# A change to a kernel

A Trainium2 kernel in Tile. Each change is traced through the code before it is run; then its result is given, and at the end why.

## The inputs

From the reference program:

~~~python
D_MODEL = 1024
BATCH = 1
SEQ = 512
DEPTH = 1
SSM_GROUP = 16
SSM_WIDTH = D_MODEL // 2
SSM_GROUPS = SSM_WIDTH // SSM_GROUP
SSM_STATE = 64
CONV_WIDTH = D_MODEL
CONV_K = 3
D_FF = 4 * D_MODEL
NORM_EPS = 1e-6
DT_MIN = 1e-3
DT_MAX = 1e-1
SPLIT_SIZES = (SSM_WIDTH, CONV_WIDTH, CONV_WIDTH, CONV_WIDTH, D_MODEL, D_MODEL)
IN_COLS = sum(SPLIT_SIZES)
SPLIT_POINTS = tuple(int(v) for v in np.cumsum(SPLIT_SIZES)[:-1])
CTX_LEN = 256
GRID_W = 64
MIX_W = D_MODEL
F_W = MIX_W // 2
F_GROUPS = 4
F_GROUP_W = F_W // F_GROUPS
DN_W = MIX_W - F_W
DN_HEADS = 4
DK = DN_W // DN_HEADS
DV = DN_W // DN_HEADS
QK_W = DN_HEADS * DK
V_W = DN_HEADS * DV
CONV_CH = 2 * QK_W + V_W
W_IN = F_W + CONV_CH + V_W + 4 * DN_HEADS
CHUNK = 64
N_GROUPS = 4
EXPERTS_PER_GROUP = 8
N_EXPERTS = N_GROUPS * EXPERTS_PER_GROUP
TOP_K = 2
D_EXPERT = D_MODEL // 2
MOE_BLOCK = 128
EPS = 1e-6
_drawn_inputs = setup_inputs
def setup_inputs(seed=0):
    out = dict(first_inputs(seed))
    for name, value in second_inputs(seed + 1).items():
        if name != "x":
            out[name + "_2"] = value
    return out
def setup_inputs(seed=0):
    import zlib
    import numpy as np
    out = dict(_drawn_inputs(seed))
    spreads = {}
    factors = {'lam_re': 64.0,
     'lam_im': 30.208,
     'log_dt': 28.752,
     'ssm_b_re': 39.779,
     'ssm_b_im': 31.544,
     'ssm_c_re': 38.712,
     'ssm_c_im': 40.552,
     'conv_b': 4.546,
     'norm_mlp_g': 2.725,
     'ctx_2': 5.347,
     'c_ctx_2': 8.0,
     'b_mod_2': 4.131,
     'norm1_g_2': 7.313,
     'onorm_g_2': 8.0,
     'norm2_g_2': 4.418,
     'b_group_2': 8.0,
     'b_router_2': 25.938,
     'final_g_2': 8.456}
    for name, (base, spread) in spreads.items():
        noise = np.random.default_rng([zlib.crc32(name.encode()), seed]).standard_normal(out[name].shape)
        drawn = base * np.exp(spread * noise) if base else spread * noise
        out[name] = __import__('jax').numpy.asarray(drawn.astype(out[name].dtype))
    for name, factor in factors.items():
        out[name] = (out[name] * factor).astype(out[name].dtype)
    return out
~~~

## The kernel

This version passes the check below. Parts that the changes do not touch are left out, as marked.

~~~python
import math
import numpy as np
from contextlib import ExitStack
from functools import partial
import concourse.bass as bass
from concourse import mybir
F32 = mybir.dt.float32
F32R = mybir.dt.float32r
BF16 = mybir.dt.bfloat16
I32 = mybir.dt.int32
AF = mybir.ActivationFunctionType
ALU = mybir.AluOpType
PSUM = bass.MemoryType.PSUM
P = 128
D = 1024
T = 512
KD = D // P
MAGIC = 1.5 * 2.0 ** 23
FILL = 1
NW = 15
NA = 5
# ... lines 22 to 27 left out
def consts_np():
    f32 = np.float32
    p = np.arange(P)
    q = p % 64
    j64 = np.arange(64)
    j32 = np.arange(32)
    parts = {}
    parts["ident"] = np.eye(P)
    same = (p[:, None] // 64) == (p[None, :] // 64)
    parts["triF"] = same & (p[:, None] <= p[None, :])
    parts["triB"] = same & (p[:, None] >= p[None, :])
    parts["same"] = same
    parts["triS"] = p[:, None] < p[None, :]
    parts["mS0"] = j64[None, :] < q[:, None]
    parts["mS1"] = j64[None, :] > q[:, None]
    parts["mI0"] = j64[None, :] >= q[:, None]
    parts["mI1"] = j64[None, :] <= q[:, None]
    odd = (p // 32) % 2
    parts["qm"] = np.stack([odd - 1.0, -1.0 * odd, 1.0 - odd, odd], 1)
    parts["pm"] = np.stack([(p // 16) % 2 == 0, (p // 16) % 2 == 1], 1)
# ... lines 48 to 53 stand in the diff
        cols += v.shape[1]
    out["c_pack"] = np.concatenate([v.astype(f32) for v in parts.values()], 1)
    def cs(num, den):
        a = 2 * np.pi * ((num % den).astype(np.float64)) / den
        return np.cos(a).astype(f32), np.sin(a).astype(f32)
    c, s = cs(p[:, None] * p[None, :], P)
    out["c_dft1"] = np.concatenate([c, s], 1)
    t = np.arange(256)
    d2 = np.zeros((P, 2, 2, 2, 256), f32)
    for par in range(2):
        c, s = cs(t[:, None] * (2 * t[None, :] + par), T)
        for tau in range(2):
            d2[:, tau, par, 0] = c[tau * P:(tau + 1) * P]
            d2[:, tau, par, 1] = -s[tau * P:(tau + 1) * P]
    out["c_dft2"] = d2.reshape(P, 2048)
    return out, off
CONSTS, COFF = consts_np()
class Kern:
    def __init__(self, tc, es, ins):
        self.tc, self.nc, self.es, self.ins = tc, tc.nc, es, ins
# ... lines 74 to 79 stand in the diff
    def pool(self, name, bufs=1, space=None, es=None, **kw):
        es = es or self.es
        if space is None:
            return es.enter_context(self.tc.tile_pool(name=name, bufs=bufs, **kw))
        return es.enter_context(self.tc.tile_pool(name=name, bufs=bufs, space=space, **kw))
# ... lines 85 to 115 left out
    def dense(self, w, aH, aL, consume, c0, ncols, r0=0, kt=8, fill=0, begun=()):
        m = 0
        for c in range(c0, c0 + ncols, 256):
            for H, L, *b in begun[m:] or self.weights(w, r0, kt, c, 256):
                ps = b[0] if b else self.pp.tile([P, T], F32, tag="acc", bufs=3, name=self.nm("acc"))
# ... lines 121 to 124 left out
    def split(self, src, H, L):
        self.nc.scalar.copy(H, src)
        self.nc.vector.tensor_sub(L, src, f(H))
    def rsqrt(self, out, v, w, q, scale, eps):
        V = self.nc.vector
        V.tensor_scalar(w, v, scale * 64 / 9, eps * 64 / 9, op0=ALU.mult, op1=ALU.add)
        V.tensor_scalar(out.bitcast(I32), w.bitcast(I32), -0.5, 1597463007.0, op0=ALU.mult, op1=ALU.add)
# ... lines 132 to 134 left out
        V.scalar_tensor_tensor(out, q, 5.0, out, op0=ALU.add, op1=ALU.mult)
        V.tensor_mul(q, out, out)
        V.scalar_tensor_tensor(q, q, -4.5 / 64, w, op0=ALU.mult, op1=ALU.mult)
        V.scalar_tensor_tensor(out, q, 1.5, out, op0=ALU.add, op1=ALU.mult)
# ... lines 139 to 142 left out
    def spread(self, ps, r, nt):
        nc = self.nc
        pt = self.pp.tile([P, T], F32, tag="tp", bufs=1, name=self.nm("tp"))
        nc.tensor.transpose(pt[:nt, :P], r, self.ident)
        rt = self.cp.tile([4, P], F32, tag="rt", bufs=2, name=self.nm("rt"))
        nc.vector.tensor_copy(rt[:nt], pt[:nt, :P])
        for t in range(nt):
            nc.tensor.matmul(ps[:, t * P:(t + 1) * P], self.ident[:nt, t:t + 1].broadcast_to([nt, P]), rt[:nt],
                             start=True, stop=True, skip_group_check=True)
    def small4(self, n=4):
        return [self.cp.tile([P, n], F32, tag=f"sm{n}{i}", bufs=2, name=self.nm("sm")) for i in range(3)]
    def exp_small(self, pool, out, x, shape, tag):
# ... lines 155 to 158 left out
        ki = pool.tile(shape, I32, tag=tag + "i", name=self.nm("ei"))
# ... lines 160 to 195 left out
    def vectors(self):
        nc, ins = self.nc, self.ins
        tes = ExitStack()
        tp = self.pool("setup", es=tes)
# ... lines 200 to 224 left out
        pt = self.pp.tile([P, T], F32, tag="tp", bufs=1, name=self.nm("tp"))
# ... lines 226 to 230 left out
        pt = self.pp.tile([P, T], F32, tag="tp", bufs=1, name=self.nm("tp"))
# ... lines 232 to 240 left out
            pt = self.pp.tile([P, T], F32, tag="acc", bufs=3, name=self.nm("acc"))
# ... lines 242 to 262 left out
    def s5_prep(self, kp, sp):
# ... lines 264 to 268 left out
        ldt, dt, mag, th, k, r, x2, s4, c4, tmp = (t(n) for n in
            ("ldt", "dt", "mag", "th", "kk", "rr", "x2", "s4", "c4", "tmp"))
        for g2 in range(2):
            src = ins["log_dt"][0].rearrange("(j g) -> g j", g=2)[g2:g2 + 1, :]
            nc.sync.dma_start(ldt[64 * g2:64 * g2 + 64, :], src.to_broadcast([64, 16]))
        V = nc.vector
# ... lines 275 to 279 left out
        V.tensor_scalar(k, k, MAGIC, None, op0=ALU.subtract)
# ... lines 281 to 287 left out
        V.tensor_scalar(q, r, 0.25, None, op0=ALU.mult)
# ... lines 289 to 293 left out
        V.scalar_tensor_tensor(s4, s4, 1.0, q, op0=ALU.add, op1=ALU.mult)
# ... lines 295 to 299 left out
        V.tensor_scalar(c4, c4, 1.0, None, op0=ALU.add)
# ... lines 301 to 330 left out
        V.tensor_tensor(fa, abB, f(ph).unsqueeze(2).broadcast_to(FS), op=ALU.mult)
        V.tensor_scalar(fb, fa, MAGIC, MAGIC, op0=ALU.add, op1=ALU.subtract)
        V.tensor_sub(fa, fa, fb)
        V.tensor_tensor(fb, abB, pl.unsqueeze(2).broadcast_to(FS), op=ALU.mult)
# ... lines 335 to 371 left out
    def s5(self, sp, u, zH, zL):
        nc = self.nc
        V, G = nc.vector, nc.gpsimd
        S = [P, T]
        def t(tag, bufs=1):
            return sp.tile(S, F32, tag=tag, bufs=bufs, name=self.nm(tag))
        st = {}
        for j in range(16):
# ... lines 380 to 405 left out
            zr, zi = m2, m4
# ... lines 407 to 433 left out
    def block1(self):
        nc, ins = self.nc, self.ins
        V, A = nc.vector, nc.scalar
        B = [P, KD, T]
# ... lines 438 to 463 left out
        cH = ap_.tile(B, F32R, tag="D", name="cH")
# ... lines 465 to 493 left out
        yb = a2.tile(B, F32, tag="F", name="yb")
        def take_yb(m, ps):
            A.copy(yb[:, m], ps)
        self.dense(ins["w_conv_out"][0], cH, cL, take_yb, 0, D, fill=1)
        def take_gc(m, ps):
            s = cv.tile([P, T], F32, tag="cg", bufs=3, name=self.nm("sg"))
            A.activation(s, ps, AF.Sigmoid, bias=b_in[:, 36 + m:37 + m])
            V.tensor_mul(yb[:, m], yb[:, m], s)
        self.dense(w_in, xH, xL, take_gc, 4608, D)
# ... lines 503 to 505 left out
        lp = tp = self.pool("late", es=aes)
        ya = lp.tile(B, F32, tag="G", name="ya")
        st = {}
        def take_gb(m, ps):
            s = tp.tile([P, T], F32, tag="sg", bufs=2, name=self.nm("sg"))
            A.activation(s, ps, AF.Sigmoid)
            st[m] = s
        self.fillers.append(self.mod((0, 1)))
# ... lines 514 to 518 left out
        mH = ap_.tile(B, F32R, tag="D", name="mH")
        mL = ap_.tile(B, F32R, tag="E", name="mL")
        def take_gs(m, ps):
            s = tp.tile([P, T], F32, tag="sg", bufs=2, name=self.nm("sg"))
            A.activation(s, ps, AF.Sigmoid, bias=b_in[:, 28 + m:29 + m])
            V.tensor_mul(s, s, ya[:, m])
            V.tensor_add(s, s, yb[:, m])
            self.split(s, mH[:, m], mL[:, m])
        self.dense(w_in, xH, xL, take_gs, 3584, D, fill=1)
# ... lines 528 to 531 left out
        self.hT = hT = hp.tile(B, F32, tag="hT", name="hT")
        self.sqa = hp.tile([P, T], F32, tag="sq", bufs=3, name="sqa")
        self.sqb = hp.tile([P, T], F32, tag="sq", bufs=3, name="sqb")
        self.to_cols(self.load_rows(ins["x"][0], "Z", a2), lambda k, pt: A.copy(hT[:, k], pt))
# ... lines 536 to 539 left out
        def take_h(m, ps):
            V.tensor_add(hT[:, m], ps, hT[:, m])
            A.activation(gH[:, m], hT[:, m], AF.Copy, scale=g[:, m:m + 1])
            V.scalar_tensor_tensor(gL[:, m], hT[:, m], g[:, m:m + 1], f(gH[:, m]), op0=ALU.mult, op1=ALU.subtract)
            if m == 0:
                A.activation(sq, hT[:, m], AF.Square)
            else:
                s = tp.tile([P, T], F32, tag="sg", bufs=2, name=self.nm("sg"))
                A.activation(s, hT[:, m], AF.Square)
                V.tensor_add(sq, sq, s)
        self.dense(ins["w_out"][0], mH, mL, take_h, 0, D)
# ... lines 551 to 556 stand in the diff
        gF = self.v["norm_final_g"]
        for gi in range(4):
            fH = ap_.tile(B, F32R, tag="D", name=self.nm("fH"))
            fL = ap_.tile(B, F32R, tag="E", name=self.nm("fL"))
            def take_f(m, ps):
                r = tp.tile([P, T], F32, tag="sg", bufs=2, name=self.nm("sg"))
# ... lines 563 to 565 left out
            self.dense(ins["w_ff1"][0], gH, gL, take_f, gi * D, D, fill=FILL)
            if gi == 0:
                ps = self.pp.tile([P, T], F32, tag="acc", bufs=3, name=self.nm("acc"))
                nc.tensor.matmul(ps, self.ones, sq, start=True, stop=True)
                w = tp.tile([P, T], F32, tag="sg", bufs=2, name=self.nm("sg"))
                V.tensor_scalar(w, ps, 1.0 / D, 1e-6, op0=ALU.mult, op1=ALU.add)
                V.reciprocal(v2, w)
            def take_o(m, ps):
                s = tp.tile([P, T], F32, tag="sg", bufs=2, name=self.nm("sg"))
                V.tensor_mul(s, ps, v2)
                V.tensor_add(hT[:, m], hT[:, m], s)
                if gi == 3:
                    for dst, sc in ((self.sqa, 1.0), (self.sqb, gF[:, m:m + 1])):
                        if m == 0:
                            A.activation(dst, hT[:, m], AF.Square, scale=sc)
                        else:
                            s = tp.tile([P, T], F32, tag="sg", bufs=2, name=self.nm("sg"))
                            A.activation(s, hT[:, m], AF.Square, scale=sc)
                            V.tensor_add(dst, dst, s)
            self.dense(ins["w_ff2"][0], fH, fL, take_o, 0, D, r0=gi * D, fill=FILL)
# ... lines 586 to 588 left out
    def bview(self, a, shape):
        return a.broadcast_to(shape)
    def setup2(self, tp):
        nc, ins = self.nc, self.ins
        cp = self.cp
        vr = tp.tile([P, P], F32, name="vr2")
# ... lines 595 to 605 left out
        gw = tp.tile([P, 8, 16], F32, name="gw")
# ... lines 607 to 612 left out
        al = tp.tile([P, 8], F32, name="al")
        nc.sync.dma_start(self.dtb, ins["dt_bias_2"].rearrange("l a h -> l (a h)").to_broadcast([P, 8]))
        nc.sync.dma_start(al, ins["a_log_2"].rearrange("l a h -> l (a h)").to_broadcast([P, 8]))
        self.exp_small(tp, self.ea, al, [P, 8], "ea")
# ... lines 617 to 621 left out
    def mod(self, ns):
        nc, ins = self.nc, self.ins
        with ExitStack() as es:
# ... lines 625 to 629 left out
            pt = self.pp.tile([P, T], F32, tag="tp", bufs=1, name=self.nm("tp"))
# ... lines 631 to 656 left out
                pt = self.pp.tile([P, T], F32, tag="tp", bufs=1, name=self.nm("tp"))
# ... lines 658 to 666 left out
        V, A = nc.vector, nc.scalar
# ... lines 668 to 670 left out
            ps = self.pp.tile([P, T], F32, tag="acc", bufs=3, name=self.nm("acc"))
# ... lines 672 to 674 left out
        pt = self.pp.tile([P, T], F32, tag="tp", bufs=1, name=self.nm("tp"))
# ... lines 676 to 678 left out
        def t_(n):
            return dp.tile(S, F32, tag=n, name=self.nm(n))
# ... lines 681 to 687 left out
        V.scalar_tensor_tensor(g, gx, 0.0, e, op0=ALU.max, op1=ALU.add)
        V.tensor_tensor(g, g, self.ea.unsqueeze(1).broadcast_to(S), op=ALU.mult)
        V.tensor_scalar(g, g, -1.0, None, op0=ALU.mult)
        return beta, g
    def delta(self, dp, nt, kT, k_tok, v_tok, beta, g, qT, Sb, fresh, E, oT):
        nc = self.nc
        V, A, M = nc.vector, nc.scalar, nc.tensor
        n = nt * P
        HT = 4 * nt
# ... lines 697 to 699 left out
        def t_(tag, shape, dt=F32, bufs=1):
            return dp.tile(shape, dt, tag=tag, bufs=bufs, name=self.nm(tag))
# ... lines 702 to 715 left out
        V.tensor_tensor(egl, gl_ps, gc, op=ALU.subtract)
# ... lines 717 to 720 left out
        pt = self.pp.tile([P, T], F32, tag="tp", bufs=1, name=self.nm("tp"))
# ... lines 722 to 760 left out
        def pairs(aT, bT, out, mask, scale):
# ... lines 762 to 773 left out
            for d in range(2):
                o = out[:, d]
                if scale is not None:
                    o4 = o.rearrange("p (h t) j -> p h t j", t=nt)
                    s4 = scale[:, :, 4 * d:4 * d + 4].rearrange("p t h -> p h t").unsqueeze(3)
# ... lines 779 to 784 left out
        NI = 2 * HT
# ... lines 786 to 813 left out
        D = {0: x1[:, :HT], 1: x2[:, HT:NI]}
# ... lines 815 to 822 left out
        for step in range(2):
            res = [q_("cp") for _ in range(nb2)]
            for i in range(NI):
                d, a = divmod(i, HT)
                for par in range(2):
                    src = slice(64 * par + 32 * (1 - d), 64 * par + 32 * (1 - d) + 32)
# ... lines 829 to 851 left out
        for d in range(2):
            u4 = U[:, d].rearrange("p (h t) j -> p h t j", t=nt)
            def sc(a):
# ... lines 855 to 890 left out
        for r in range(nch):
            fc = {0: r, 1: nch - 1 - r}
            es = esr[:, r]
            vn = self.pp.tile([P, T], F32, tag="tp", bufs=1, name=self.nm("vn"))
# ... lines 895 to 931 left out
            if qT is not None:
                po = q_("o")
                at = [divmod(fc[d], 2) for d in range(2)]
# ... lines 935 to 957 left out
        ps = self.pp.tile([P, T], F32, tag="tp", bufs=1, name=self.nm("tp"))
# ... lines 959 to 966 left out
        pt = self.pp.tile([P, T], F32, tag="tp", bufs=1, name=self.nm("tp"))
# ... lines 968 to 970 left out
    def tok(self, src, dst, nt, h):
        nc = self.nc
        pt = self.pp.tile([P, T], F32, tag="tp", bufs=1, name=self.nm("tp"))
# ... lines 974 to 978 left out
        V, A = nc.vector, nc.scalar
# ... lines 980 to 1003 left out
            pt = self.pp.tile([P, T], F32, tag="tp", bufs=1, name=self.nm("tp"))
# ... lines 1005 to 1020 left out
            ps = self.pp.tile([P, T], F32, tag="acc", bufs=3, name=self.nm("acc"))
# ... lines 1022 to 1046 left out
    def x_path(self):
        nc, ins = self.nc, self.ins
        V, A, M, Q = nc.vector, nc.scalar, nc.tensor, nc.gpsimd
        B = [P, KD, T]
        nt = 4
        hT, hp = self.hT, self.hp
# ... lines 1053 to 1062 left out
            return self.pp.tile([P, T], F32, tag="acc", bufs=3, name=self.nm("acc"))
# ... lines 1064 to 1077 left out
        r1, e_ = (self.cp.tile([P, 4], F32, name=n) for n in ("r1", "s1"))
# ... lines 1079 to 1081 left out
        first = [(*hl, acc_()) for hl in self.weights(w, 0, 8, 1024, 256)]
# ... lines 1083 to 1135 left out
            pt = self.pp.tile([P, T], F32, tag="tp", bufs=1, name=self.nm("tp"))
# ... lines 1137 to 1148 left out
        E = hp.tile([P, 8, T], F32, tag="hT", name="E")
        late, Sb = {}, [self.S0]
        def oT_():
            late["o"] = dp.tile([P, 4, T], F32, tag="qT", name="oT")
            Sb.append(dp.tile([P, 8, P], F32, tag="pad0", name="S1"))
# ... lines 1154 to 1232 left out
        on = self.v["onorm_g_2"]
# ... lines 1234 to 1260 left out
        self.acc = rp.tile([P, 4, D], F32, name="x3")
        self.ew = [self.pool("ewa", reuse_waits="tile")]
# ... lines 1263 to 1266 left out
        ps = self.pp.tile([P, T], F32, tag="tp", bufs=1, name=self.nm("tp"))
# ... lines 1268 to 1270 left out
        V.tensor_tensor(self.wr, self.wr, G2.unsqueeze(2).broadcast_to([P, 8, 36]), op=ALU.mult)
# ... lines 1272 to 1293 left out
        self.rsqrt(r, ps[:, :4], w_, q_, 1.0 / D, 1e-6)
        self.rows = [rp.tile([P, D], F32, tag=f"rows{t}", name=f"rows{t}") for t in range(4)]
        self.wes.close()
        self.route(lt_ps, r)
    def route(self, lt_ps, r2):
        nc, ins = self.nc, self.ins
        V, A, M = nc.vector, nc.scalar, nc.tensor
        rp = self.rp
        self.xmd = self.dr.tile([T + 1, D], F32, name="xmd")
        es = ExitStack()
        self.ew.append(self.pool("ewb", reuse_waits="tile"))
        self.lp = lp = self.pool("lists")
        self.rank = lp.tile([P, 4, 32], F32, name="rank")
        self.vals = vals = lp.tile([P, 4, 16, 6], F32R, name="vals")
        self.toks = lp.tile([P, 4, 2], F32R, name="toks")
        self.extra = lp.tile([1, 33], I32, name="extra")
        self.both = lp.tile([1, 16], I32, name="both")
# ... lines 1311 to 1317 left out
        lg_ps = self.pp.tile([P, T], F32, tag="tp", bufs=1, name="lg")
        for t in range(4):
            M.transpose(lg_ps[:, 36 * t:36 * t + 36], lt[:, t * P:(t + 1) * P], self.ident[:36, :36])
        for t in range(4):
            A.activation(self.rows[t], self.acc[:, t], AF.Copy, scale=r2[:, t:t + 1])
            nc.scalar.dma_start(self.xmd[t * P:(t + 1) * P, :], self.rows[t])
        zr = xp.tile([1, D], F32, name="zr")
        nc.gpsimd.memset(zr, 0.0)
        nc.scalar.dma_start(self.xmd[T:T + 1, :], zr)
        cnt = [0]
        def t_(*shape, dt=F32):
            cnt[0] += 1
            return xp.tile([P, *shape], dt, name=f"rt{cnt[0]}")
        L = t_(4, 36)
        V.tensor_tensor(L, lg_ps[:, :144].rearrange("p (t c) -> p t c", c=36),
                        r2.unsqueeze(2).broadcast_to([P, 4, 36]), op=ALU.mult)
        V.tensor_tensor(L, L, self.br.unsqueeze(1).broadcast_to([P, 4, 36]), op=ALU.add)
        X = mybir.AxisListType.X
        iota = self.c["iota"]
        def bc(a, n):
            return a.unsqueeze(2).broadcast_to([P, 4, n])
        def first_max(a, n):
            m, q, pm, oh = t_(4), t_(4, n), t_(4), t_(4, n)
            V.tensor_reduce(m, a, axis=X, op=ALU.max)
            V.tensor_tensor(q, a, bc(m, n), op=ALU.is_equal)
            V.scalar_tensor_tensor(q, q, -100.0, iota[:, :n].unsqueeze(1).broadcast_to([P, 4, n]),
                                   op0=ALU.mult, op1=ALU.add)
            V.tensor_reduce(pm, q, axis=X, op=ALU.min)
            V.tensor_tensor(oh, q, bc(pm, n), op=ALU.is_equal)
            return m, oh
        def softmax(a, m, n):
            e, s = t_(4, n), t_(4)
            V.tensor_tensor(e, a, bc(m, n), op=ALU.subtract)
            A.activation(e, e, AF.Exp)
            V.tensor_reduce(s, e, axis=X, op=ALU.add)
            V.reciprocal(s, s)
            V.tensor_tensor(e, e, bc(s, n), op=ALU.mult)
            return e
        def pick(e, oh, n):
            q, s = t_(4, n), t_(4)
            V.tensor_mul(q, e, oh)
            V.tensor_reduce(s, q, axis=X, op=ALU.add)
# ... lines 1360 to 1364 left out
        ogB = og.unsqueeze(3).broadcast_to(S4)
        V.tensor_tensor(el, L[:, :, 4:].rearrange("p t (g e) -> p t g e", g=4), ogB, op=ALU.mult)
        V.tensor_reduce(elg, el.rearrange("p t g e -> p t e g"), axis=X, op=ALU.add)
# ... lines 1368 to 1370 left out
        _, o2 = first_max(e2, 8)
        oh12, mk = t_(4, 8), t_(4, 32, dt=BF16)
        def spread(a, b):
            V.tensor_tensor(a.rearrange("p t (g e) -> p t g e", g=4), ogB, b.unsqueeze(2).broadcast_to(S4), op=ALU.mult)
# ... lines 1375 to 1381 stand in the diff
            M.matmul(rk[:, 32 * (4 - n):128], one, mk[:, :n], start=False, stop=(n == 1), skip_group_check=True)
        for t in range(4):
            M.matmul(rk[0:1, 128:160], one[:, 0:1], mk[:, t], start=(t == 0), stop=(t == 3), skip_group_check=True)
        V.scalar_tensor_tensor(self.rank, rk[:, :128].rearrange("p (t e) -> p t e", e=32), 1.0, mk,
# ... lines 1386 to 1389 left out
        V.tensor_scalar(ov, ov, MAGIC, MAGIC, op0=ALU.add, op1=ALU.subtract)
        V.tensor_scalar(ov, ov, 0.0, None, op0=ALU.max)
        V.tensor_copy(self.extra[:, :32], ov)
        V.tensor_reduce(q, ov, axis=X, op=ALU.max)
# ... lines 1394 to 1398 left out
        p1, p2 = pick(pe, o1, 8), pick(pe, o2, 8)
# ... lines 1400 to 1406 left out
        V.tensor_tensor(w12, o1, bc(p1, 8), op=ALU.mult)
        V.tensor_tensor(e2, o2, bc(p2, 8), op=ALU.mult)
        V.tensor_add(w12, w12, e2)
# ... lines 1410 to 1415 stand in the diff
                V.tensor_copy(hi, w4[:, :, a, c])
                V.tensor_sub(v4[:, :, a, :, 3 + 2 * c], w4[:, :, a, c], f(hi))
        es.close()
    def moe(self, out):
        nc, ins, tc = self.nc, self.ins, self.tc
        V, A, M = nc.vector, nc.scalar, nc.tensor
# ... lines 1422 to 1424 left out
        acc = self.acc
        wg, wu, wd = (ins[f"w_{n}_2"][0] for n in ("gate", "up", "down"))
        iota = self.c["iota"]
        r1 = self.rp.tile([P, 4, 512], F32, tag="h3a", name="moe1")
# ... lines 1429 to 1448 stand in the diff
                                  w[e, k0 * P:(k0 + n) * P].rearrange("(k p) c -> p k c", p=P))
                ts.append(tl.rearrange("p (k c) -> p k c", k=n))
            return ts
        def onehot(p):
            oh = t_("oh", [P, 4, P], F32R, 2, self.lp)
            V.tensor_tensor(oh.rearrange("p t (e s) -> p t e s", e=2),
                            iota[:, :64].unsqueeze(1).unsqueeze(1).broadcast_to([P, 4, 2, 64]),
                            ranks(p).unsqueeze(3).broadcast_to([P, 4, 2, 64]),
                            op=ALU.is_equal)
            return oh
        def per_slot(oh, v):
            pw = p_("cb", 3)
            for t in range(4):
                M.matmul(pw[:, :v.shape[-1]], oh[:, t], v[:, t], start=(t == 0), stop=(t == 3))
            return pw
        def gather(out_, idx):
            nc.gpsimd.indirect_dma_start(
                out=out_, out_offset=None, in_=self.xmd,
                in_offset=bass.IndirectOffsetOnAxis(ap=idx, axis=0))
        def index(pw, tag):
            idx = t_("idx" + tag, [P, 1], I32, 2, self.lp)
# ... lines 1470 to 1485 stand in the diff
                for k in range(4):
                    kk = 4 * hf + k
                    M.transpose(ps[:, k * P:(k + 1) * P], xt[:, kk * P:(kk + 1) * P], self.ident)
                for k in range(4):
                    kk = 4 * hf + k
                    A.activation(xs[:, kk], ps[:, k * P:(k + 1) * P], AF.Identity, scale=self.G2[:, kk:kk + 1],
                                 bias=self.sh2[:, kk:kk + 1])
        def gate_up(ws, xs, s0, tag="gu", bufs=1, between=(), start=4):
            gu = p_(tag, bufs)
            between = list(between)
            for k in range(8):
                if k >= start:
                    for fn in between[:3 if k < 6 else 1 if k == 6 else 0]:
                        fn()
                        between.remove(fn)
                for j in range(2):
                    M.matmul(gu[64 * j:64 * j + 64], xs[:, k, s0:s0 + 64], ws[2 * (k // 4) + j][:, k % 4],
                             start=(k == 0), stop=(k == 7), tile_position=(0, 64 * j), skip_group_check=True)
            A.activation(sg, gu[64:], AF.Silu)
            V.tensor_mul(hid, gu[:64], sg)
            for fn in between:
                fn()
        def hidden(first=V.tensor_copy):
            pt = p_("tr", 1)
            for q in range(4):
                M.transpose(pt[:, q * 64:(q + 1) * 64], hid[:, q * P:(q + 1) * P], self.ident[:64, :64])
            hT = t_("hT", [P, 4, 64])
# ... lines 1513 to 1531 stand in the diff
            def part(j, t):
                cs = slice(512 * j, 512 * j + 512)
                ps = p_("cb", 3)
                for n, (oT, yy) in enumerate(es):
                    M.matmul(ps, oT[:, t * P:(t + 1) * P], yy[:, cs], start=(n == 0), stop=(n == len(es) - 1))
                V.tensor_add(acc[:, t, cs], acc[:, t, cs], ps)
            return [partial(part, j, t) for j in range(2) for t in range(4) if es]
        def places(rank, o, n, tag):
            oh = t_("oh" + tag, [P, 4, P], F32R)
            ne = rank.shape[2]
            rk = t_("rk" + tag, [P, 4, ne])
            V.tensor_scalar(rk, rank, -float(o), None, op0=ALU.add)
            S_ = [P, 4, ne, n]
            for r in range(0, P, ne * n):
                V.tensor_tensor(oh[:, :, r:r + ne * n].rearrange("p t (e s) -> p t e s", e=ne),
                                iota[:, :n].unsqueeze(1).unsqueeze(1).broadcast_to(S_),
                                rk.unsqueeze(3).broadcast_to(S_), op=ALU.is_equal)
            return oh
        def ranks(p):
            return self.rank[:, :, expert(2 * p):expert(2 * p) + 9:8]
        xb1 = r1[:, 3].rearrange("p (k s) -> p k s", k=8)
# ... lines 1553 to 1557 left out
        def normed(ps, xb):
            S_ = [P, 8, 64]
            V.tensor_tensor(xb, ps.rearrange("p (k s) -> p k s", k=8), self.G2.unsqueeze(2).broadcast_to(S_), op=ALU.mult)
            V.tensor_tensor(xb, xb, self.sh2.unsqueeze(2).broadcast_to(S_), op=ALU.add)
            return xb
        def block_up(ws, xb, h):
            gu = p_("dn", 1)
            for k in range(8):
                for o in range(4):
                    j, c = divmod(o, 2)
                    M.matmul(gu[32 * o:32 * o + 32, :256], xb[:, k, 32 * h:32 * h + 32],
                             ws[2 * (k // 4) + j][:, k % 4, 256 * c:256 * c + 256],
                             start=(k == 0), stop=(k == 7), tile_position=(0, 32 * o), skip_group_check=True)
            sb, hb = (t_(n, [P, 256])[:64] for n in ("sb", "hb"))
# ... lines 1572 to 1578 stand in the diff
            hT = t_("hTb", [P, 4, 32])
            V.tensor_copy(hT.rearrange("p (c h) s -> p h c s", h=2), pt[:, :P].rearrange("p (h c s) -> p h c s", h=2, c=2))
            dn = p_("dn", 1)
            for q in range(4):
# ... lines 1583 to 1590 stand in the diff
                A.copy(yyb[32 * h:32 * h + 32, cs], yb[a])
                V.tensor_sub(yyb[64 + 32 * h:96 + 32 * h, cs], yb[a], f(yH[a]))
        def more(p, pw):
            idx, w = index(pw, "1"), listed(pw, 32, "1")
            at = t_("at", [P, 1], bufs=3)
            V.tensor_scalar(at, pw[:, 0:1], float(T), None, op0=ALU.add)
            nx = nc.values_load(self.both[0:1, p:p + 1], min_val=0, max_val=28,
# ... lines 1598 to 1604 stand in the diff
            V.tensor_copy(idx, w[:64, :, 0])
            return idx, w
        def rows2(far, h):
            gather(xt1[64:], far[0][:, h:h + 1])
        def vals(p):
            return self.vals[:, :, p]
        def wide_up(ws):
            gate_up(ws, normed(prepare(64), t_("xb2", [P, 8, 64])), 0, "cb", 3)
        def wide_down(ws, w):
            for fn in combined([down(ws, hidden(), w[:, 1:2], w[:, 0:1], yx, "b")]):
                fn()
# ... lines 1616 to 1627 stand in the diff
                            ies.enter_context(tc.If(nx > 1 + 2 * b))
                            far = further(per_slot(places(ranks(i // 2), 96 + 64 * b, 64, "b"), vals(i // 2)))
                            rows2(far, i % 2)
# ... lines 1631 to 1637 stand in the diff
        with tc.high_priority():
            ohs = [onehot(p) for p in range(2)]
            pw = per_slot(ohs[0], self.toks)
# ... lines 1641 to 1647 stand in the diff
        for o in range(4):
            nc.scalar.dma_start(m5b[32 * o:32 * o + 32], self.mod5[:, 256 * o:256 * o + 256].to_broadcast([32, 256]))
        yyb, yx = t_("yyb", [P, D], F32R), t_("rows3", [P, D], F32R, pool=self.rp)
        for j in range(2):
            V.tensor_scalar(yyb[:, 512 * j:512 * j + 512], iota, 0.0, None, op0=ALU.mult)
            A.activation(xt1[:, 512 * j:512 * j + 512], iota, AF.Copy, scale=0.0)
        columns()
        oh1, oh2 = places(ranks(0), 64, 32, "b"), places(ranks(0), 96, 64, "2")
        firsts, far = [], None
        def ahead():
            nonlocal far
# ... lines 1659 to 1671 stand in the diff
            if h and p < 15:
# ... lines 1673 to 1686 stand in the diff
            else:
                if p < 15:
                    columns()
                if p < 14:
                    pw = per_slot(oh, vals(p + 2))
            hT = hidden(V.tensor_copy if h else A.copy)
            if p < 15:
                if h == 0:
# ... lines 1695 to 1701 stand in the diff
                wv.append(fetch(pw))
            elif i == 29:
                nc.scalar.dma_start(xt, ins["final_g_2"].rearrange("(a d) -> a d", a=1).to_broadcast([P, D]))
            if pw1:
                firsts.append(more(p + 1, pw1))
            now = far
            if pw2:
# ... lines 1709 to 1719 stand in the diff
            for i in range(32):
                nx = length(i)
                with tc.If(nx > last):
                    ws = load(i)
                    rc = t_("rc", [P, 4, 2])
                    V.tensor_scalar(rc, ranks(i // 2), -32.0 * last, None, op0=ALU.add)
                    with tc.For_i(last, nx, 2):
                        V.tensor_scalar(rc, rc, -64.0, None, op0=ALU.add)
                        far = further(per_slot(places(rc, 0, 64, "b"), vals(i // 2)))
                        rows2(far, i % 2)
                        wide_up(ws)
# ... lines 1731 to 1737 stand in the diff
                cs = slice(512 * j, 512 * j + 512)
                parts[4 * j + t]()
                A.activation(sq[:, cs], acc[:, t, cs], AF.Square, accum_out=s2[:, t, j:j + 1])
            if t % 2:
                ss, r, w, q = (mp.tile([P, 2], F32, name=f"f{n}{t}") for n in "srwq")
                V.tensor_add(ss, s2[:, t - 1:t + 1, 0], s2[:, t - 1:t + 1, 1])
                self.rsqrt(r, ss, w, q, 1.0 / D, 1e-6)
                rr[t - 1], rr[t] = r[:, 0:1], r[:, 1:2]
        for t in range(4):
            a = acc[:, t]
# ... lines 1748 to 1751 left out
                V.scalar_tensor_tensor(a, a, rr[t], fg, op0=ALU.mult, op1=ALU.mult)
            (nc.sync, nc.scalar)[t % 2].dma_start(out[t * P:(t + 1) * P, :], a)
    def run(self, out):
        self.ppes = ExitStack()
# ... lines 1756 to 1761 stand in the diff
        self.ppes.close()
        self.moe(out)
_INS = ["x", "norm_mix_g", "w_in", "b_in", "lam_re", "lam_im", "log_dt", "ssm_b_re", "ssm_b_im", "ssm_c_re",
        "ssm_c_im", "ssm_d", "w_glu_a", "w_glu_b", "conv_w", "conv_b", "w_conv_out", "w_out", "norm_mlp_g", "w_ff1",
# ... lines 1766 to 1768 left out
_OUT = (1, T, D)
# ... lines 1770 to 1772 left out
def kernel(**inputs):
# ... lines 1774 to 1778 left out
    data = {n: np.ascontiguousarray(inputs[n]) for n in _INS}
    data.update(CONSTS)
    for name, a in data.items():
        arrays[f"in_{name}_dram"] = a
        ins[name] = nc.dram_tensor(f"in_{name}_dram", a.shape, mybir.dt.from_np(a.dtype), kind="ExternalInput").ap()
# ... lines 1784 to 1788 left out
~~~

## The check

Each version is built for the chip and then run in the instruction-level simulator with its race detector on. The run must end, and the outputs must be finite and agree with the reference within bounds. A version can fail by a data race, a semaphore race, a deadlock, NaN or inf, wrong values, a read of memory that it has not written, or a refusal by the build. The simulator fills memory that was never written with NaN and refuses most reads of bytes that still belong to an earlier tile. Tile gives a tile its slot at its first write; tiles of one tag take their slots in the order in which the code first writes them, while other ready work may be reordered; a deadlock over slots is found when the kernel is built.

## Change 1, to the kernel above

~~~diff
--- before.py
+++ after.py
@@ -48,6 +48,7 @@
     parts["ab"] = np.tile(np.concatenate([np.arange(32) * 16, np.arange(16)]), (P, 1))
     parts["iota"] = np.tile(np.arange(T), (P, 1))
     parts["tok"] = np.stack([p + P * t - T for t in range(4)], 1)
+    parts["sc"] = np.stack([4 * T + p // 64, 2 * (p % 64), 8 * T + p // 32, 4 * (p % 32)], 1)
     out, off, cols = {}, {}, 0
     for k, v in parts.items():
         off[k] = (cols, v.shape[1])
@@ -74,6 +75,7 @@
         self.n = 0
         self.fillers = []
         self.chunk = 0
+        self.turn = 1
     def nm(self, s):
         self.n += 1
         return f"{s}_{self.n}"
@@ -551,6 +553,10 @@
         aes.close()
         fes = ExitStack()
         tp = self.pool("ff", es=fes)
+        zr = tp.tile([P, D], F32, name="zr")
+        nc.gpsimd.memset(zr, 0.0)
+        for t in range(0, 2 * T, P):
+            nc.scalar.dma_start(self.yd[t:t + P], zr)
         v2 = tp.tile([P, T], F32, name="v2")
         xp = self.pool("ctxk", es=fes)
         self.fillers.append(self.ctx_path(xp))
@@ -1375,7 +1381,7 @@
         V.tensor_add(oh12, o1, o2)
         spread(mk, oh12)
         V.tensor_copy(self.toks, self.c["tok"].unsqueeze(2).broadcast_to([P, 4, 2]))
-        V.tensor_copy(vals[:, :, :, 0:2], self.c["tok"].unsqueeze(2).unsqueeze(3).broadcast_to([P, 4, 16, 2]))
+        V.tensor_copy(vals[:, :, :, 0], self.c["tok"].unsqueeze(2).broadcast_to([P, 4, 16]))
         rk = self.pp.tile([P, T], F32, tag="q", bufs=4, name="rk")
         M.matmul(rk[:, :128], tri, mk, start=True, stop=False, skip_group_check=True)
         for n in (3, 2, 1):
@@ -1410,6 +1416,13 @@
         spread(wt, w12)
         w4 = wt.rearrange("p t (a c b) -> p t a c b", a=2, c=2)
         v4 = vals.rearrange("p t (b a) v -> p t a b v", a=2)
+        s2, tk, d2 = t_(4, 32), t_(4), t_(4, 2, 8)
+        spread(s2, o2)
+        s4 = s2.rearrange("p t (a c b) -> p t a c b", a=2, c=2)
+        V.tensor_scalar(tk, self.c["tok"], -float(T), None, op0=ALU.add)
+        V.tensor_tensor(d2, s4[:, :, :, 0], s4[:, :, :, 1], op=ALU.add)
+        for a in range(2):
+            V.scalar_tensor_tensor(v4[:, :, a, :, 1], d2[:, :, a], float(T), bc(tk, 8), op0=ALU.mult, op1=ALU.add)
         for a in range(2):
             for c in range(2):
                 hi = v4[:, :, a, :, 2 + 2 * c]
@@ -1429,20 +1442,22 @@
         yr = self.rp.tile([P, 2, D], F32R, tag="h3b", name="moey")
         xt, xs, xt1 = (self.rp.tile([P, D], F32, tag=f"rows{t}", name=f"moe2{t}") for t in range(3))
         xs = xs.rearrange("p (k s) -> p k s", k=8)
-        m5, y, sg, hid = r1[:, 0], r1[:, 1], r1[64:, 2], r1[:64, 2]
+        m5, sg, hid = r1[:, 0], r1[64:, 2], r1[:64, 2]
         def t_(tag, shape, dt=F32, bufs=1, pool=mp):
             return pool.tile(shape, dt, tag=tag, bufs=bufs, name=self.nm(tag))
         def p_(tag, bufs):
             return pp.tile([P, 512], F32, tag=tag, bufs=bufs, name=self.nm(tag))
         def expert(i):
             return i % 4 * 8 + i // 4
+        def chunk(name, dt=F32):
+            c = self.chunk % NW
+            self.chunk += 1
+            return self.ew[c >= NA].tile([P, 2048], dt, tag=f"ew{c}", name=self.nm(name))
         def load(i):
             e = expert(i)
             ts = []
             for w, k0, n in ((wu, 0, 4), (wg, 0, 4), (wu, 4, 4), (wg, 4, 4), (wd, 0, 2), (wd, 2, 2)):
-                c = self.chunk % NW
-                self.chunk += 1
-                tl = self.ew[c >= NA].tile([P, 2048], F32, tag=f"ew{c}", name=self.nm("ew"))
+                tl = chunk("ew")
                 if UNGATED < self.chunk <= NW:
                     A.copy(tl[0:1, 0:1], go)
                 nc.sync.dma_start(tl.rearrange("p (k c) -> p k c", k=n),
@@ -1470,16 +1485,30 @@
             V.tensor_scalar(idx, pw[:, 0:1], float(T), None, op0=ALU.add)
             return idx
         def listed(pw, n, tag):
-            w = t_("wv" + tag, [P, 2, 2], F32, 4)
-            V.tensor_scalar(w[:, :, 0], pw[:, 0:1].broadcast_to([P, 2]), float(T), None, op0=ALU.add)
+            w = t_("wv" + tag, [P, 2, 3], F32, 4)
+            V.tensor_scalar(w[:, :, 0:3:2], pw[:, 0:2].unsqueeze(1).broadcast_to([P, 2, 2]), float(T), None, op0=ALU.add)
             V.tensor_reduce(w[:, :, 1], pw[:, 2:6].rearrange("p (e v) -> p e v", e=2), axis=X, op=ALU.add)
             for b in range(0, P, 2 * n):
                 V.tensor_copy(w[b + n:b + 2 * n, 0], w[b:b + n, 0])
                 V.tensor_copy(w[b:b + n, 1], w[b + n:b + 2 * n, 1])
             return w
+        def targets(w, n, tag):
+            m = P // n
+            base, own = (self.c["sc"][:, m - 2 + i:m - 1 + i] for i in range(2))
+            q, a = (t_(x + tag, [P, 2]) for x in ("tq", "ta"))
+            sx = t_("sx" + tag, [P, 2], I32, 4)
+            V.scalar_tensor_tensor(q, w[:, :, 2], float(T), own.broadcast_to([P, 2]), op0=ALU.is_equal, op1=ALU.mult)
+            V.tensor_scalar(a, w[:, :, 2], -float(T), float(m), op0=ALU.add, op1=ALU.mult)
+            V.scalar_tensor_tensor(sx, a, base, q, op0=ALU.add, op1=ALU.add)
+            return sx
+        def scatter(sx, src, m):
+            nc.gpsimd.indirect_dma_start(
+                out=self.yd.rearrange("r (m c) -> (r m) c", m=m),
+                out_offset=bass.IndirectOffsetOnAxis(ap=sx, axis=0), in_=src, in_offset=None)
         def fetch(pw):
             gather(xt, index(pw, ""))
-            return listed(pw, 64, "")
+            w = listed(pw, 64, "")
+            return w, targets(w, 64, "")
         def columns():
             for hf in range(2):
                 ps = p_("xt", 2)
@@ -1513,19 +1542,24 @@
             for q, put in ((0, first), (2, V.tensor_copy)):
                 put(hT[:, q:q + 2], pt[:, 64 * q:64 * q + 128].rearrange("p (k s) -> p k s", k=2))
             return hT
-        def down(ws, hT, wsl, idf, yy, tag=""):
+        def outputs(ws, hT, wsl):
             dn = p_("dn", 1)
             for q in range(4):
                 for j in range(2):
                     M.matmul(dn[64 * j:64 * j + 64], hT[:, q], ws[4 + q // 2][:, q % 2, 512 * j:512 * j + 512],
                              start=(q == 0), stop=(q == 3), tile_position=(0, 64 * j), skip_group_check=True)
+            self.turn = 4 - self.turn
+            y = r1[:, self.turn]
             V.scalar_tensor_tensor(y, dn, wsl, m5, op0=ALU.mult, op1=ALU.mult)
+            return y
+        def down(ws, hT, wsl, idf, yy, tag=""):
+            y = outputs(ws, hT, wsl)
             for j in range(2):
                 cs = slice(512 * j, 512 * j + 512)
                 a, b = slice(64 * j, 64 * j + 64), slice(64 - 64 * j, P - 64 * j)
                 A.copy(yy[a, cs], y[a])
                 V.tensor_sub(yy[b, cs], y[a], f(yy[a, cs]))
-            oT = t_("oh" + tag if tag else "oT", [P, T], F32R, 1 if tag else 2)
+            oT = t_("oh" + tag, [P, T], F32R) if tag else t_("oh", [P, T], F32R, 2, self.lp)
             V.tensor_scalar(oT, iota, idf, None, op0=ALU.is_equal)
             return oT, yy
         def combined(es):
@@ -1572,7 +1606,7 @@
             A.activation(sb, gu[64:, :256], AF.Silu)
             V.tensor_mul(hb, gu[:64, :256], sb)
             return hb
-        def block_down(ws, w, hb, h):
+        def block_down(ws, w, hb, h, sx):
             pt = p_("tr", 1)
             for c in range(2):
                 M.transpose(pt[:, c * 64:c * 64 + 64], hb[:, c * P:c * P + P], self.ident[:64, :64])
@@ -1583,8 +1617,12 @@
                 for o in range(4):
                     M.matmul(dn[32 * o:32 * o + 32, :256], hT[:, q], ws[4 + q // 2][:, q % 2, 256 * o:256 * o + 256],
                              start=(q == 0), stop=(q == 3), tile_position=(0, 32 * o), skip_group_check=True)
-            yb, yH = t_("sb", [P, 256]), t_("hb", [P, 256], F32R)
+            yb = t_("sb", [P, 256])
             V.scalar_tensor_tensor(yb, dn[:, :256], w[:, 1:2], m5b, op0=ALU.mult, op1=ALU.mult)
+            if sx is not None:
+                scatter(sx, yb, 4)
+                return
+            yH = t_("hb", [P, 256], F32R)
             A.copy(yH, yb)
             for o in range(4):
                 cs, a = slice(256 * o, 256 * o + 256), slice(32 * o, 32 * o + 32)
@@ -1598,7 +1636,7 @@
                                 engines=[mybir.EngineType.Pool])
             with tc.If(nx > 0):
                 gather(xt1[:64], idx[:64])
-            return w, at
+            return w, at, targets(w, 32, "1") if p < 15 else None
         def further(pw):
             w = listed(pw, 64, "2")
             idx = t_("idx2", [64, 2], I32, 2, self.lp)
@@ -1616,12 +1654,15 @@
         def length(i, **kw):
             e = expert(i)
             return nc.values_load(self.extra[0:1, e:e + 1], min_val=0, max_val=14, **kw)
-        def longer(i, ws, nx, w, xb, far):
+        def longer(i, ws, nx, first, xb, far):
+            w, sx = first[0], first[2]
+            if sx is not None:
+                sx = sx[:, i % 2:i % 2 + 1]
             with tc.If(nx > 0):
                 with tc.If(nx > 1) as more_:
                     hb = block_up(ws, xb, i % 2)
                     wide_up(ws)
-                    block_down(ws, w[:, i % 2], hb, i % 2)
+                    block_down(ws, w[:, i % 2], hb, i % 2, sx)
                     wide_down(ws, far[1][:, i % 2])
                     with ExitStack() as ies:
                         for b in range(1, INLINE):
@@ -1631,7 +1672,7 @@
                             wide_up(ws)
                             wide_down(ws, far[1][:, i % 2])
                 with more_.Else():
-                    block_down(ws, w[:, i % 2], block_up(ws, xb, i % 2), i % 2)
+                    block_down(ws, w[:, i % 2], block_up(ws, xb, i % 2), i % 2, sx)
         engs = [mybir.EngineType.PE, mybir.EngineType.DVE, mybir.EngineType.Activation, mybir.EngineType.Pool]
         mes = ExitStack()
         mes.enter_context(tc.manual_schedule(engines={mybir.EngineType.PE}))
@@ -1641,7 +1682,8 @@
             gather(xt, index(pw, ""))
             go = t_("go", [1, 1])
             A.copy(go, xt[0:1, 0:1])
-        wv = [listed(per_slot(ohs[0], vals(0)), 64, "")]
+        w0 = listed(per_slot(ohs[0], vals(0)), 64, "")
+        wv = [(w0, targets(w0, 64, ""))]
         nc.scalar.dma_start(m5[:64], self.mod5[:, :512].to_broadcast([64, 512]))
         nc.scalar.dma_start(m5[64:], self.mod5[:, 512:].to_broadcast([64, 512]))
         m5b = t_("m5b", [P, 256])
@@ -1659,13 +1701,19 @@
             wv.append(fetch(per_slot(ohs[1], vals(1))))
             firsts.append(more(0, per_slot(oh1, vals(0))))
             far = further(per_slot(oh2, vals(0)))
-        pair, prev = [], []
+        pair = []
         nx = length(0, engines=engs)
         for i in range(32):
             p, h = divmod(i, 2)
             if h == 0 and p < 14:
                 oh = onehot(p + 2)
             ws = load(i)
+            if i == 31:
+                for t in range(4):
+                    tl = chunk("yd").rearrange("p (c d) -> p c d", c=2)
+                    nc.sync.dma_start(tl, self.yd[:2 * T].rearrange("(c t p) d -> t p c d", c=2, p=P)[t])
+                    for j in range(2):
+                        V.tensor_add(acc[:, t], acc[:, t], tl[:, j])
             if i:
                 with tc.If(length(i, engines=[mybir.EngineType.Pool]) > 1):
                     rows2(far, h)
@@ -1673,14 +1721,13 @@
                 oh2 = places(ranks(p + 1), 96, 64, "2")
             if h == 0 and 0 < p < 15:
                 oh1 = places(ranks(p + 1), 64, 32, "b")
-            gate_up(ws, xs, 64 * h, between=combined(pair if i == 31 else prev) if i else [ahead],
+            gate_up(ws, xs, 64 * h, between=combined(pair) if i == 31 else [] if i else [ahead],
                     start=4 if i else 1)
             if i == 0:
                 with tc.If(length(0, engines=[mybir.EngineType.Pool]) > 1):
                     rows2(far, 0)
                 oh1 = places(ranks(1), 64, 32, "b")
             nx0, nx = nx, length(i + 1, engines=engs) if i < 31 else None
-            prev = []
             pw = pw1 = pw2 = None
             if h == 0:
                 ps = prepare(0)
@@ -1695,7 +1742,11 @@
                     pw1 = per_slot(oh1, vals(p + 1))
                 else:
                     pw2 = per_slot(oh2, vals(p + 1))
-            pair.append(down(ws, hT, wv[p][:, h, 1:2], wv[p][:, h, 0:1], yr[:, h]))
+            w, sx = wv[p]
+            if p < 15:
+                scatter(sx[:, h:h + 1], outputs(ws, hT, w[:, h, 1:2]), 2)
+            else:
+                pair.append(down(ws, hT, w[:, h, 1:2], w[:, h, 0:1], yr[:, h]))
             if h == 0:
                 xb = normed(ps, xb1)
             if pw:
@@ -1709,11 +1760,11 @@
                 far = further(pw2)
             if i == 31:
                 most = nc.values_load(self.extra[0:1, 32:33], min_val=0, max_val=14)
-            longer(i, ws, nx0, firsts[p][0], xb, now)
-            if h:
-                ob = t_("ob", [P, T], F32R)
+            longer(i, ws, nx0, firsts[p], xb, now)
+            if i == 31:
+                ob = t_("oh2", [P, T], F32R)
                 V.tensor_scalar(ob, iota, firsts[p][1], None, op0=ALU.is_equal)
-                prev, pair = pair + [(ob, yyb)], []
+                pair.append((ob, yyb))
         mes.close()
         last = 1 + 2 * INLINE
         with tc.If(most > last):
@@ -1731,7 +1782,7 @@
                         wide_down(ws, far[1][:, i % 2])
         fg, sq = xt, xs.rearrange("p k s -> p (k s)")
         s2 = mp.tile([P, 4, 2], F32, name="s2")
-        parts = combined(prev[1:])
+        parts = combined(pair[1:])
         rr = [None] * 4
         for t in range(4):
             for j in range(2):
@@ -1756,6 +1807,7 @@
         self.es.enter_context(self.ppes)
         self.dr = self.pool("dram", space=bass.MemoryType.DRAM)
         self.mod5 = self.dr.tile([1, D], F32, name="mod5")
+        self.yd = self.dr.tile([2 * T + 64, D], F32, name="yd")
         self.setup()
         self.block1()
         self.x_path()
~~~

### Trace

1. Hunks in order.
- `parts["sc"]` adds a [P,4] constant.
- `self.turn = 1` is new trace-time state.
- The `ff` pool gains `zr` [P,D], and eight DMAs zero `yd[0:1024]`.
- `vals[..., 0]` is written alone. Column 1 gets `d2*T + tk`.
- `y` leaves its fixed row, and `chunk()` is factored out of `load`.
- `listed` becomes three wide, and `targets`, `scatter` and `outputs` appear.
- Tag `oT` moves to `oh` in `self.lp`, and `ob` moves to tag `oh2`.
- `block_down` scatters when `sx` is not None. `more` returns three items.
- At i == 31, four `yd` chunks are read and added to `acc`.
- `prev` is gone. `yd` is a DRAM tile [1088, D].

2. Does column 1 carry the right row? `c["tok"]` is token-512, so `tk` is token-1024. Pair p = 2b+a holds experts (a,0,b) and (a,1,b), which lie in different groups. A token picks both experts in one group through `ogB`, so summing c = 0 and 1 in `d2` cannot mix two choices. Column 1 is token-1024, or token-512 for the second choice. The shapes `v4[:, :, a, :, 1]`, `d2[:, :, a]` and `bc(tk, 8)` are all [P,4,8]. `o2` is intact, since `V.tensor_tensor(e2, o2, bc(p2, 8)...)` still reads it.

3. `listed` adds 512 to `pw[:, 0:2]`, broadcast over e, into `w[:, :, 0:3:2]`, shape [P,2,2]. Field 2 of a filled slot is token-512 + 512*second. An empty slot gives 512. A filled one is at most 511, so the equality test is unambiguous. The copies `w[b + n:b + 2 * n, 0]` now move three values, so each expert's rows are repeated on both halves, or on all four quarters for n = 32.

4. `targets`, n = 64, m = 2: `base` is sc column 0, 2048 + p//64. Token 5, first choice: (5-512-512)*2 + 2048 + j = 10 + j. Token 511, second: (511-512)*2 + 2048 + j = 2046 + j. Empty, p = 127: 0 + 2049 + 126 = 2175, the last row of the [2176,512] view. For n = 32, m = 4, base is column 2: empty p = 127 gives 4096+3+124 = 4223, below 4352. All values are exact in fp32 and are written to I32.

5. Do scatter indices repeat within one DMA? The Trainium skill's DMA page says a repeated destination keeps only one writer. Empty slots land at 1024 + p%64 (or p%32) with their own column part, and filled slots are distinct tokens. Unique.

6. Coverage of `yd`: ranks 0..63 come from `outputs` and 64..95 from `block_down`. Ranks from 96 go through `wide_down` straight into `acc`. Unwritten rows below 1024 stay zero from the eight DMAs (t = 0, 128, ..., 896). The trash rows are never read. No row is written before its zeroing, because WAW on the DRAM tile is tracked and `block1` runs first.

7. Pair 15: `targets(...) if p < 15 else None`, so i = 30 and 31 use `down` and `yyb`. `yyb` starts at zero and is touched only there. At i = 31, `combined(pair)` holds i = 30. Afterwards pair is [30, 31, (ob, yyb)], and `pair[1:]` gives the other two. Counted once each.

8. Tags: `oh` in lp has two slots. The last `onehot` is p = 15, made at i = 26 and read at i = 27, so i = 30 and 31 take free slots. `oh2` in mp was last needed for `places(ranks(15), 96...)`. The dynamic loop uses tag "b" only, so `ob` survives to the tail.

9. Chunks: before i = 31 the count is 186. `load` takes 186..191, and yd takes 192..195, slots 12, 13, 14, 0. The former tiles are 177..180, of i = 29 and 30, whose readers are all earlier in program order. The read `"(c t p) d -> t p c d"` gives [128,2,1024], matching `tl`. It must follow every scatter. The whole-view `out=self.yd.rearrange(...)` gives Tile the overlap, so the read waits for their completion. No cycle is seen.

10. Does the alternating `y` row hit something? `self.turn = 4 - self.turn` gives 3, 1, 3, 1 at each traced call of `outputs`. Row 3 is `xb1 = r1[:, 3]`. It is filled by `xb = normed(ps, xb1)` after `outputs` at even i and read by `block_up(ws, xb, i % 2)` at both i and i+1. The main call must therefore take row 3 only at even i.

11. Calls per i: one main, one `wide_down`, and `INLINE - 1` more, so 1 + INLINE. The value of `INLINE` is in lines left out. If it is even, say 2: i = 0 takes 3, 1, 3 and i = 1 takes 1, 3, 1. The main call lands on 3 at even i (xb1 is dead, refilled next) and on 1 at odd i. If it is odd, the main call takes 3 always and ruins `xb1` before `longer` at odd i.

12. With 2, the remaining exposure is the b = 1 call at even i, row 3, after that i's `block_up`. It runs only under `nx > 3`, meaning more than 160 tokens for one expert against an average of 32, and matters only if expert i+1 also overflows. At odd i, the first wide call takes row 3, but `hb` was already computed. The loop `for b in range(1, INLINE)` has a body only from 2 on, which favours 2 without proving it. Tile orders these accesses, so this hazard could only give wrong values.

13. The remaining operands: `scatter` reads [P,512] or [P,256] of SBUF with [P,1] I32 offsets. `base` is a pointer scalar at partition 0, and no PSUM operand reaches GpSimd. `zr` adds 4 KiB to `ff`, whose total cannot be formed. The `mp` pool loses `oT` and `ob`.

14. Weighing: indices, coverage, tags and ordering close. The riskiest new access is `y = r1[:, self.turn]` over `xb1`. With an even INLINE the refill by `normed` closes it on the normal path. With an odd value, or a very heavy even expert, the values would be wrong. The lean is toward a pass, with wrong values as the alternative.

Verdict before the run: it passes the check (chance of passing: 56 in 100).

### Result

The version passed the check. It also gave the right result on a Trainium2 chip.

## Why change 1 passed

A near version deadlocked:

~~~text
DeadlockException: Deadlock detected!
Tile ew_3787_24257 (needed by I-24237, BassTileConditionalBlock from kernel.py::1771) is waiting for a slot of tag 'ew4' of pool 'ewa' (bufs=1); all of that tag's slots are held by oT_3653_23392.
If the tiles on a line above must be live at the same time, raise bufs= for their tag or give some of them another tag.
  line 1838, in kernel: with tile.TileContext(nc) as tc:
~~~

From that version to this one:

~~~diff
--- before.py
+++ after.py
@@ -1560,5 +1560,5 @@
                 A.copy(yy[a, cs], y[a])
                 V.tensor_sub(yy[b, cs], y[a], f(yy[a, cs]))
-            oT = t_("oh" + tag, [P, T], F32R) if tag else places_of[len(pair)]
+            oT = t_("oh" + tag, [P, T], F32R) if tag else t_("oh", [P, T], F32R, 2, self.lp)
             V.tensor_scalar(oT, iota, idf, None, op0=ALU.is_equal)
             return oT, yy
@@ -1618,9 +1618,10 @@
                     M.matmul(dn[32 * o:32 * o + 32, :256], hT[:, q], ws[4 + q // 2][:, q % 2, 256 * o:256 * o + 256],
                              start=(q == 0), stop=(q == 3), tile_position=(0, 32 * o), skip_group_check=True)
-            yb, yH = t_("sb", [P, 256]), t_("hb", [P, 256], F32R)
+            yb = t_("sb", [P, 256])
             V.scalar_tensor_tensor(yb, dn[:, :256], w[:, 1:2], m5b, op0=ALU.mult, op1=ALU.mult)
             if sx is not None:
                 scatter(sx, yb, 4)
                 return
+            yH = t_("hb", [P, 256], F32R)
             A.copy(yH, yb)
             for o in range(4):
@@ -1708,4 +1709,10 @@
                 oh = onehot(p + 2)
             ws = load(i)
+            if i == 31:
+                for t in range(4):
+                    tl = chunk("yd").rearrange("p (c d) -> p c d", c=2)
+                    nc.sync.dma_start(tl, self.yd[:2 * T].rearrange("(c t p) d -> t p c d", c=2, p=P)[t])
+                    for j in range(2):
+                        V.tensor_add(acc[:, t], acc[:, t], tl[:, j])
             if i:
                 with tc.If(length(i, engines=[mybir.EngineType.Pool]) > 1):
@@ -1755,14 +1762,6 @@
                 most = nc.values_load(self.extra[0:1, 32:33], min_val=0, max_val=14)
             longer(i, ws, nx0, firsts[p], xb, now)
-            if i == 29:
-                for t in range(4):
-                    tl = chunk("yd").rearrange("p (c d) -> p c d", c=2)
-                    nc.sync.dma_start(tl, self.yd[:2 * T].rearrange("(c t p) d -> t p c d", c=2, p=P)[t])
-                    for j in range(2):
-                        V.tensor_add(acc[:, t], acc[:, t], tl[:, j])
-                tl = chunk("oT", F32R)
-                places_of = [tl[:, 512 * j:512 * j + 512] for j in range(3)]
             if i == 31:
-                ob = places_of[2]
+                ob = t_("oh2", [P, T], F32R)
                 V.tensor_scalar(ob, iota, firsts[p][1], None, op0=ALU.is_equal)
                 pair.append((ob, yyb))
~~~

The easiest place to break is the slot life of the last one-hot tiles. `parts = combined(pair[1:])` reads the `oT` of i = 31 and `ob` after `with tc.If(most > last):`, whose body calls `load(i)` again and so walks the ring of 15 `ew` tags.

The near version took all three one-hots from that ring: `tl = chunk("oT", F32R)` at i = 29. After 30 loads of six the count is 180. The four yd chunks take 180 to 183 and `oT` takes 184, and 184 % 15 = 4, the `ew4` of the message. Loads 30 and 31 use 185 to 196. The first load in the conditional starts at 197, and its third chunk, 199, wants `ew4`. By the line numbers of the diff, line 1771 of the near version is `with tc.If(most > last):`, so this block waits for a slot whose reader comes after the block. The rule comes from the message: with `bufs=1`, all the tag's slots are held by `oT_3653_23392`.

Here `t_("oh", [P, T], F32R, 2, self.lp)` and `t_("oh2", [P, T], F32R)` hold those tiles. Of the one-hot tags, the conditional writes only `ohb`. The yd chunks are 192 to 195, and their `V.tensor_add` readers stand before the block, so tail loads from 196 find their slots releasable.

The trace in hindsight. Step 8 decided it: `oh` has two free slots by i = 30, and "The dynamic loop uses tag "b" only, so `ob` survives to the tail". Step 9's counts (186, 192 to 195, former tiles 177 to 180) recount correctly, but it stopped at "No cycle is seen" without following the tail's loads around the ring.

Steps 11 and 12 rested on `INLINE`, which is left out, and leaned on a guess of 2. The pass shows the rows of `y` do no harm on these inputs. The exposure of step 12, `xb1` overwritten under nx > 3 at even i, remains in the passing version if `INLINE` is 2. Whether any run takes that path is not shown. The chip result settles the indices and the order of scatters and reads for the tested inputs.

To carry over. When a tile is moved into a ring of single-slot tags, count the ring forward to its last reader, through loads inside later conditional blocks. A reader that must stay after such a block, with the same single-slot tag written inside it, is a deadlock at build.
